# A change to a kernel

A Trainium2 kernel in Tile. Each change is traced through the code before it is run; then its result is given, and at the end why.

## The inputs

From the reference program:

~~~python
D_MODEL = 1024
BATCH = 1
SEQ = 512
DEPTH = 1
NSA_HEADS = 8
NSA_KV_GROUPS = 2
NSA_HEAD_DIM = 64
CMP_LEN = 32
CMP_STRIDE = 16
CMP_HIDDEN = 256
SEL_BLOCK = 64
SEL_TOPK = 16
WINDOW = 512
MLA_HEADS = 8
MLA_NOPE = 64
MLA_ROPE = 32
MLA_V = 64
MLA_Q_RANK = 384
MLA_KV_RANK = 256
ROPE_THETA = 10000.0
D_FF = 4 * D_MODEL
Q_BLOCK = 128
EPS = 1e-6
FORCE_BONUS = 1000.0
NSA_HG = NSA_HEADS // NSA_KV_GROUPS
NSA_Q_DIM = NSA_HEADS * NSA_HEAD_DIM
NSA_KV_DIM = NSA_KV_GROUPS * NSA_HEAD_DIM
IN_SPLITS = (NSA_Q_DIM, NSA_KV_DIM, NSA_KV_DIM, NSA_KV_DIM, NSA_KV_DIM, NSA_KV_DIM, NSA_KV_DIM,
             3 * NSA_HEADS, MLA_Q_RANK, MLA_KV_RANK, MLA_ROPE, D_MODEL, D_MODEL)
IN_DIM = sum(IN_SPLITS)
CHUNK = 64
D_MIX = D_MODEL
D_SSM = D_MIX // 2
D_ATT = D_MIX - D_SSM
SSM_GROUP = 16
N_SSM_GROUPS = D_SSM // SSM_GROUP
SSM_STATE = 64
HEAD_DIM = 64
N_HEADS = D_ATT // HEAD_DIM
LEFT_CHUNKS = 8
BAND = (LEFT_CHUNKS + 1) * CHUNK
MAX_REL = 128
D_IN = D_SSM + 3 * D_ATT
def setup_inputs(seed=0):
    out = dict(first_inputs(seed))
    for name, value in second_inputs(seed + 1).items():
        if name != "x":
            out[name + "_2"] = value
    return out
def setup_inputs(seed=0):
    import zlib
    import numpy as np
    out = dict(_drawn_inputs(seed))
    spreads = {}
    factors = {'b_ada': 2.714,
     'g_mix': 4.721,
     'pe_ck': 8.0,
     'pe_cv': 4.979,
     'g_cq': 8.0,
     'g_ckv': 7.012,
     'ssm_lam_re_2': 200.0,
     'ssm_b_glu_2': 8.0,
     'g_mlp': 3.154,
     'ssm_lam_im_2': 36.632,
     'ssm_log_dt_2': 39.904,
     'ssm_b_re_2': 50.344,
     'ssm_b_im_2': 50.88,
     'ssm_c_re_2': 50.616,
     'ssm_c_im_2': 50.36}
    for name, (base, spread) in spreads.items():
        noise = np.random.default_rng([zlib.crc32(name.encode()), seed]).standard_normal(out[name].shape)
        drawn = base * np.exp(spread * noise) if base else spread * noise
        out[name] = __import__('jax').numpy.asarray(drawn.astype(out[name].dtype))
    for name, factor in factors.items():
        out[name] = (out[name] * factor).astype(out[name].dtype)
    return out
~~~

## The kernel

This version passes the check below. Parts that the changes do not touch are left out, as marked.

~~~python
import numpy as np
from contextlib import ExitStack
import concourse.bass as bass
import concourse.tile as tile
from concourse import mybir
from concourse._compat import with_exitstack
F32 = mybir.dt.float32
F32R = mybir.dt.float32r
I32 = mybir.dt.int32
AF = mybir.ActivationFunctionType
OP = mybir.AluOpType
PSUM = bass.MemoryType.PSUM
DRAM = bass.MemoryType.DRAM
AX = mybir.AxisListType
T = 512
# ... lines 16 to 21 left out
for _name, _w in (("b_ada", 48), ("g_mix", 8), ("g_mlp", 8), ("g_final", 8), ("g_cq", 3), ("g_ckv", 2),
                  ("g_mix2", 8), ("g_ssm", 4), ("g_att", 4), ("g_ffn", 8), ("g_final2", 8), ("b_glu", 4),
                  ("d_skip", 4), ("c", 8), ("pe_k", 16), ("pe_v", 16), ("w_ck2", 256), ("w_cv2", 128),
                  ("rel0", 8)):
    VEC[_name] = (_n, _n + _w)
# ... lines 27 to 34 stand in the diff
        self.raw, self.hl = {}, {}
        self.nd = self.ns = 0
        self.done = -1
    def add(self, ap, split=True):
        self.src.append(ap)
        self.do_split.append(split)
        return len(self.src) - 1
    def dma(self, upto):
        while self.nd <= min(upto, len(self.src) - 1):
            i = self.nd
            t = self.praw.tile([128, self.src[i].shape[1]], F32, tag="wraw", name=f"wr{i}")
            self.nc.sync.dma_start(t, self.src[i])
            self.raw[i] = t
            self.nd += 1
    def split_next(self, limit):
        while self.ns <= limit and self.ns < len(self.src) and not self.do_split[self.ns]:
            self.ns += 1
        if self.ns > limit or self.ns >= len(self.src):
            return False
# ... lines 54 to 70 stand in the diff
        while self.ns <= i:
            if not self.split_next(i):
                break
    def get(self, i):
        return self.hl[i]
def merge(gens):
# ... lines 77 to 92 left out
def drain(g):
    for _ in g:
        pass
def chain(*gens):
    for g in gens:
        yield from g
@with_exitstack
def tile_kernel(ctx: ExitStack, tc: tile.TileContext, A, out):
    nc = tc.nc
    ctx.enter_context(tc.manual_schedule())
# ... lines 103 to 113 stand in the diff
    dr = pool("dr", 1, DRAM)
    uid = [0]
    def nm(s):
        uid[0] += 1
# ... lines 118 to 123 stand in the diff
        return smp.tile([128, n], F32, tag="sm", name=nm(name))
    def f(t):
        return t.bitcast(F32)
    def mm(o, l, r, start, stop):
        nc.tensor.matmul(o, l, r, start=start, stop=stop, skip_group_check=True)
    def dump(name, tiles):
        if name in DBG:
            for i, t in enumerate(tiles):
                nc.gpsimd.dma_start(DBG[name][i], t)
    act, dve, pe, gp = nc.scalar, nc.vector, nc.tensor, nc.gpsimd
# ... lines 134 to 137 left out
    def V(name):
        a, b = VEC[name]
        return vec[:, a:b]
    ones = cst.tile([128, 1], F32, name="ones")
# ... lines 142 to 144 left out
    mod = cst.tile([128, 48], F32, name="mod")
    ca = cst.tile([128, 32], F32, name="ca")
    def hilo(src, scale=None, bias=None, hi=None, lo=None, name="x"):
        h = slot(F32R, name + "h") if hi is None else hi
# ... lines 149 to 177 stand in the diff
        ms = small(4, "ms")
        dve.tensor_scalar(ms, p[:, 0:4], 1.0 / n, EPS, op0=OP.mult, op1=OP.add)
        r = small(4, "rs")
        gp.tensor_tensor(r, ms, mhalf[:, 0:4], op=OP.pow)
# ... lines 182 to 187 left out
    def rstd_sb(acc, n, tag="T"):
        p = spread(rstd_of(acc, n, tag), tag)
        R = slot(F32, "R")
        act.copy(R, p)
        return R
    jobs = []
# ... lines 194 to 205 stand in the diff
                    h, l = W.get(ids[k // kk])
                    c = (k % kk) * cols + m * 128
                    xh, xl = X[k]
                    mm(p, h[:, c:c + 128], xh, k == 0, False)
                    mm(p, h[:, c:c + 128], xl, False, False)
                    mm(p, l[:, c:c + 128], xh, False, k == nk - 1)
                    yield 0.65
# ... lines 213 to 218 stand in the diff
            X = xs()
            for t in range(4):
                p = bank(tag)
                ts = slice(t * 128, (t + 1) * 128)
                for k in range(nk):
                    h, l = W.get(ids[k // kk])
                    c = (k % kk) * n
                    xh, xl = X[k]
                    mm(p[:, :n], xh[:, ts], h[:, c:c + n], k == 0, False)
                    mm(p[:, :n], xl[:, ts], h[:, c:c + n], False, False)
                    mm(p[:, :n], xh[:, ts], l[:, c:c + n], False, k == nk - 1)
                    yield 0.65 * n / 512
                evac(t, p)
        jobs.append(Job(ids, gen, nk * 4))
        return len(jobs) - 1
    def raw_job(srcs, body, steps):
        ids = [W.add(s, False) for s in srcs]
        def gen():
            yield from body(ids)
        jobs.append(Job(ids, gen, steps))
        return len(jobs) - 1
# ... lines 240 to 247 stand in the diff
            todo = len(jobs[cur[0] + 1].pieces) if cur[0] + 1 < len(jobs) else 0
            done = 0
            for c in j.gen():
# ... lines 251 to 255 left out
            W.done = max(j.pieces)
            for i in j.pieces:
                if not W.do_split[i]:
                    W.raw.pop(i, None)
# ... lines 260 to 283 stand in the diff
        for j in range(8):
            mm(p[:, j:j + 1], acc[:, j * 128:(j + 1) * 128], ones, True, True)
        dve.tensor_tensor(mod[:, 8 * b:8 * b + 8], p[:, 0:8], V("b_ada")[:, 8 * b:8 * b + 8], op=OP.add)
        yield 1.7
    state = {}
    h1 = []
    DT = slot(F32, "DT")
    MK = slot(F32, "MK")
    CS = slot(F32, "CS")
    NBC = [slot(F32, "nbc") for _ in range(2)]
# ... lines 294 to 300 stand in the diff
                    src = bass.AP(tensor=s.tensor, offset=s.offset, ap=[list(s.ap[0]), [2, 16], [16, 31]])
                    d = FM[half * 64:(half + 1) * 64, :, g * 31:(g + 1) * 31]
                    if g:
                        act.copy(d, src)
# ... lines 305 to 309 left out
        def kcvc(m, p):
            comp["k" if m == 0 else "v"] = comp_flat(p, "k" if m == 0 else "v")
        def kskw(m, p):
            for g in range(2):
                kA, kL = slot(F32R, "kA"), slot(F32R, "kL")
                s = p[g * 64:(g + 1) * 64]
                o = (g * 64, (1 - g) * 64)
# ... lines 317 to 323 stand in the diff
                return qd(0)(0, p)
            tg = slot(F32, "tg")
            act.activation(tg[0:24], p[0:24], AF.Tanh, scale=0.5)
# ... lines 327 to 340 left out
            state["G"] = G
        def v(t, p):
# ... lines 343 to 349 stand in the diff
                for e in range(2):
                    state["q", 2 * (2 * i + m) + e] = q_parts(p, e, NSA_SCALE)
            return ev
        def qd(i):
            def ev(m, p):
                z = slot(F32, "zqd")
                act.copy(z, p)
                state["qd", i + m] = z
            return ev
        def gates(which, i):
# ... lines 360 to 373 stand in the diff
    wi = A["w_in"]
    def comp_mlp(which):
        def body(ids):
            FM = comp.pop(which)
            p = bank("S")
            pv = p[:, 0:124].rearrange("p (m n) -> p m n", m=2)
            for a in range(16):
                w = W.raw[ids[a // 4]]
                for m in range(2):
# ... lines 383 to 391 stand in the diff
            p2 = bank("S")
            if which == "k":
                w2 = V("w_ck2").rearrange("p (k c) -> p k c", k=2)
# ... lines 395 to 397 left out
                kA, kL = slot(F32R, "kcA"), slot(F32R, "kcL")
                gp.memset(f(kA)[:, 0:64], 0.0)
                gp.memset(f(kL)[:, 0:128], 0.0)
                kA = kA[:, 0:64].rearrange("p (g c) -> p g c", g=2)
# ... lines 402 to 408 left out
            else:
# ... lines 410 to 413 left out
                for g in range(2):
# ... lines 415 to 418 left out
                    for h in range(4):
                        r = slice(32 * h, 32 * h + 31)
                        act.activation(VC[r, h, 0:64], pg, AF.Copy, scale=0.5)
                        dve.scalar_tensor_tensor(VC[r, h, 64:128], pg, 0.5, f(VC)[r, h, 0:64], op0=OP.mult,
                                                 op1=OP.subtract)
                    state["VC", g] = VC
# ... lines 425 to 432 stand in the diff
    linV([wi[3, 0], wi[3, 1]], 4, 8, H1, z_evac("v"))
    z(4, z_evac("q")(0))
    z(5, z_evac("q")(1))
    j_att1 = len(jobs)
# ... lines 437 to 442 left out
    j_mla = len(jobs)
    cqs, ckvs = [], []
    def uv_evac(t, p):
        for half in range(2):
# ... lines 447 to 453 stand in the diff
        for e in range(2):
# ... lines 455 to 461 stand in the diff
    def uq_evac(j):
        def ev(m, p):
            q32, t2 = slot(F32, "q32"), slot(F32, "qt")
            act.activation(q32[0:64], p[0:64], AF.Copy, scale=MLA_SCALE)
            dve.scalar_tensor_tensor(q32[64:96], p[64:96], MLA_SCALE, CS[64:96], op0=OP.mult, op1=OP.mult)
            dve.scalar_tensor_tensor(t2[64:96], p[96:128], MLA_SCALE, CS[96:128], op0=OP.mult, op1=OP.mult)
# ... lines 468 to 486 stand in the diff
                ypart[i] = y
            else:
                dve.tensor_tensor(y, y, ypart.pop(i), op=OP.add)
                yhl.append(hilo(y, scale=0.5, name="y"))
# ... lines 491 to 517 stand in the diff
        q = slot(F32, "r2")
        dve.tensor_tensor(q, r, r, op=OP.mult)
        fh.append(hilo(q, name="f"))
# ... lines 521 to 550 left out
    def qk2_evac(j):
        def ev(m, p):
# ... lines 553 to 555 left out
            else:
                kl = slot(F32R, "k2l")
                for e in range(2):
                    kA = slot(F32R, "k2A")
# ... lines 560 to 566 stand in the diff
        def ev(t, p):
# ... lines 568 to 574 stand in the diff
        linT([w2[j, 0], w2[j, 1]], 4, 8, H3, u_evac(j))
    j_v2 = len(jobs)
    linV([w2[6, 0], w2[6, 1]], 4, 8, H3, v2_evac(0))
    linT([w2[2, 0], w2[2, 1]], 4, 8, H3, qk2_evac(0))
    j_att2 = len(jobs)
    linT([w2[3, 0], w2[3, 1]], 4, 8, H3, qk2_evac(1))
    linV([w2[7, 0], w2[7, 1]], 4, 8, H3, v2_evac(1))
    linT([w2[4, 0], w2[4, 1]], 4, 8, H3, qk2_evac(2))
# ... lines 583 to 589 stand in the diff
            t = slot(F32, "gt")
            act.activation(t, p, AF.Tanh, scale=0.5, bias=ca[:, 8 + i:9 + i])
            y = yg[i]
            dve.scalar_tensor_tensor(y, t, 1.0, y, op0=OP.add, op1=OP.mult)
            sss.add(y, 0.25)
        return ev
    for j in range(2):
        linT([A["w_glu"][j]], 4, 4, lambda: gl, glu_evac(j))
# ... lines 598 to 604 stand in the diff
            dve.tensor_tensor(x3[i], p, x2[i], op=OP.add)
            ss3.add(x3[i])
# ... lines 607 to 632 left out
    for c, nk in enumerate((8, 8, 6)):
# ... lines 634 to 640 left out
    class Unit:
        def __init__(self, passes, nb, gate, vst, O, first, last, fin):
            self.passes, self.nb, self.gate, self.vst = passes, nb, gate, vst
            self.O, self.first, self.last, self.fin_ = O, first, last, fin
            self.P, self.st = {}, {}
            self.pT = {}
        def qk(self, i):
            n = 128 * (i + 1)
            S = bank("S")
            ps_ = self.passes(i)
            for a, (l, r) in enumerate(ps_):
                mm(S[:, :n], l, r, a == 0, a == len(ps_) - 1)
            P = sbp.tile([128, n], F32, tag=f"sb{i}", name=nm("sb"))
            st = small(4, "st")
            dve.tensor_tensor_reduce(out=P, in0=S[:, :n], in1=self.nb()[:, 384 - 128 * i:512], scale=1.0,
                                     scalar=3e38, op0=OP.add, op1=OP.min, accum_out=st[:, 0:1])
            act.activation(P, P, AF.Exp, scale=-1.0, bias=st[:, 0:1], accum_out=st[:, 1:2])
            self.P[i], self.st[i] = P, st
            return max(107, 54 * (i + 1)) * len(ps_) / 1e3
        def sc(self, i):
            P, st = self.P[i], self.st.pop(i)
            dve.reciprocal(st[:, 2:3], st[:, 1:2])
            if self.gate is None:
                dve.tensor_scalar(P, P, st[:, 2:3], None, op0=OP.mult)
            else:
                dve.tensor_scalar(P, P, st[:, 2:3], self.gate(i), op0=OP.mult, op1=OP.mult)
        def tr(self, js):
# ... lines 668 to 670 left out
            for j in js:
                offs.append((j, c))
                for i in range(j, 4):
                    pe.transpose(p[:, c:c + 128], self.P[i][:, j * 128:(j + 1) * 128], ident)
# ... lines 675 to 681 stand in the diff
        def pv(self, js):
            cost = 0
            O = self.O()
            for j in js:
                h, l, c = self.pT.pop(j)
                n = 512 - 128 * j
                v = self.vst(j)
                mm(O[:, 128 * j:], v, h[:, c:c + n], self.first and j == 0, False)
                mm(O[:, 128 * j:], v, l[:, c:c + n], False, self.last and j == 3)
                cost += 2 * max(107, n * 0.42) / 1e3
            return cost
        def fin(self):
            if self.fin_ is not None:
# ... lines 695 to 732 stand in the diff
            obank[key] = bank("O")
        return obank[key]
    def o_fin(key, h, store, cb):
        def fn():
            O = obank.pop((key, h))
            d = 64 * (h % 2)
            if h % 2 == 0:
                store["o32"] = slot(F32, "o32")
# ... lines 741 to 776 stand in the diff
                try:
# ... lines 778 to 786 stand in the diff
        Sv = S.rearrange("p (i h c) -> p i h c", i=4, h=4)
        for i in range(4):
            for h in range(4):
                qA = state["q", 4 * g + h]
                cs = slice(128 * i, 128 * (i + 1))
# ... lines 792 to 796 left out
        dve.tensor_tensor(P, S, NBC[g], op=OP.add)
# ... lines 798 to 801 left out
        act.activation(P, P, AF.Exp, scale=-1.0)
# ... lines 803 to 816 left out
        units = []
# ... lines 818 to 842 left out
                def cb(o32):
                    o_nsa.append(hilo(o32, name="on"))
# ... lines 845 to 852 left out
    dump("pc", [f(state["pc", 0][0])])
    def nsa_stream():
        us = nsa_units()
        def pre(s):
# ... lines 857 to 880 stand in the diff
        for h in range(8):
            def passes(i, h=h):
                kH, kL = state["km", h]
                qh, ql = state["qm", h]
                cs = slice(128 * i, 128 * (i + 1))
                n = 128 * (i + 1)
                return [(qh[0:96, cs], kH[0:96, :n]), (ql[0:96, cs], kH[0:96, :n]), (qh[0:96, cs], kL[0:96, :n])]
            def cb(o32):
                o_mla.append(hilo(o32, name="om"))
            units.append(Unit(passes, lambda: MK, None,
# ... lines 891 to 906 stand in the diff
    dump("o_mla", [f(h) for h, _ in o_mla])
    go(run(j_out))
    dump("y", [f(h) for h, _ in yhl])
    while bgs:
# ... lines 911 to 917 left out
    yhl.clear()
    R1 = rstd_sb(ss1, 1024)
    dve.scalar_tensor_tensor(ca[:, 0:8], mod[:, 32:40], 1.0, V("g_mlp"), op0=OP.add, op1=OP.mult)
    for i in range(8):
# ... lines 922 to 927 stand in the diff
    rho8 = cst.tile([128, 16], F32, name="rho8")
    def ssm_pre():
        buf = [None, T]
# ... lines 931 to 1027 left out
        for half in range(2):
            C, S = slot(F32, "tC").rearrange("p (g c) -> p g c", g=8), slot(F32, "tS").rearrange("p (g c) -> p g c", g=8)
# ... lines 1030 to 1064 left out
        for o in range(4):
# ... lines 1066 to 1111 left out
            C, S = tabs[o // 2]
# ... lines 1113 to 1121 left out
    rb = cst.tile([8, 257], F32, name="rb")
# ... lines 1123 to 1128 left out
    go(run(j_b2), every=7.0)
# ... lines 1130 to 1149 left out
    R1 = slot(F32, "R")
    act.copy(R1, spread(r1))
    dve.tensor_tensor(ca[:, 16:24], V("g_final"), V("g_mix2"), op=OP.mult)
    for i in range(8):
# ... lines 1154 to 1159 stand in the diff
        dve.scalar_tensor_tensor(t, t, V("g_final")[:, i:i + 1], R1, op0=OP.mult, op1=OP.mult)
# ... lines 1161 to 1168 stand in the diff
        for w in range(5):
            t = slot(F32, "rec")
            gp.dma_start(t, srec[o, w])
            rec.append(t)
        tbs, (pcr, pci) = rec[0:2], rec[2:4]
        c4 = rec[4].rearrange("p (w g c) -> p w g c", w=2, g=4)
        C, S = c4[:, 0], c4[:, 1]
# ... lines 1176 to 1185 left out
        X = bank("T").rearrange("p (w g c) -> p w g c", w=2, g=4)
# ... lines 1187 to 1192 left out
        mk = lambda n: slot(F32, n)[:, 0:256].rearrange("p (g c) -> p g c", g=4)
# ... lines 1194 to 1211 left out
        c0, c1 = slice(0, 63), slice(1, 64)
# ... lines 1213 to 1243 left out
        act.activation(t, t, AF.Tanh, scale=0.7978845608028654)
        dve.scalar_tensor_tensor(y, t, 1.0, y, op0=OP.add, op1=OP.mult)
        yg[o] = y
        gl.append(hilo(y, scale=0.5, name="gl"))
        yield 0.0
    nb2 = {}
    def bias2(h):
        if h not in nb2:
            t = slot(F32, "nb2")
            e = es[h:h + 1]
            gp.dma_start(t[:, 256:512], bass.AP(tensor=e.tensor, offset=e.offset + 127, ap=[[383, 128], [1, 256]]))
            gp.tensor_scalar(t[:, 0:256], V("rel0")[:, h:h + 1].to_broadcast([128, 256]), -1.0, None, op0=OP.mult)
            gp.memset(t[0:64, 448:512], BIG)
# ... lines 1257 to 1263 stand in the diff
        for h in range(8):
            r = 64 * (h % 2)
            def passes(i, h=h, r=r):
                kA, kL = state["k2", h]
                qA = state["q2", h]
                cs = slice(128 * i, 128 * (i + 1))
                n = 128 * (i + 1)
                return [(qA[:, cs], kA[:, :n]), (qA[r:r + 64, cs], kL[r:r + 64, :n])]
            def cb(o32):
                y_att.append(o32)
                ssa.add(o32)
# ... lines 1275 to 1280 left out
        def pre(s):
            nb2.pop(s - 1, None)
            bias2(s)
            if s + 1 < 8:
                bias2(s + 1)
            while ("k2", s) not in state or ("V2", 3, s // 4) not in state:
                yield None
# ... lines 1288 to 1292 left out
    for key in list(state):
        if key[0] in ("q2", "k2", "V2"):
# ... lines 1295 to 1297 left out
    dve.tensor_scalar(ca[:, 24:28], V("g_ssm"), 0.25, None, op0=OP.mult)
    for src, ss, g in (([yg[i] for i in range(4)], sss, ca[:, 24:28]), (y_att, ssa, V("g_att"))):
        R = rstd_sb(ss, 512)
        for i in range(4):
# ... lines 1302 to 1307 stand in the diff
        gp.dma_start(x2[i], x2d[i])
    go(run(j_ffn))
    mixed.clear()
    dump("x3", [x3[i] for i in range(8)])
    R = rstd_sb(ss3, 1024)
    for i in range(8):
# ... lines 1314 to 1319 stand in the diff
    for i in range(8):
        t = slot(F32, "o")
        dve.scalar_tensor_tensor(t, x3[i], V("g_final2")[:, i:i + 1], R, op0=OP.mult, op1=OP.mult)
        (nc.sync if i % 2 else nc.scalar).dma_start(out[i], t)
def _tiles(w, kk, cols):
    K, N = w.shape
    return w.reshape(K // (128 * kk), kk, 128, N // cols, cols).transpose(3, 0, 2, 1, 4).reshape(
        N // cols, K // (128 * kk), 128, kk * cols)
def layout(inp):
    I = {k: np.asarray(v) for k, v in inp.items()}
    f32 = np.float32
    A = {}
# ... lines 1332 to 1354 left out
    A["cs"] = np.concatenate([np.zeros((64, T), f32), cos, cos, -sin, sin]).astype(f32)
    t = np.arange(T).reshape(4, 128).T[:, :, None, None]
    ce = (16 * np.arange(32) + 31)[None, None, None, :]
    sl = 2.0 ** -(np.arange(8).reshape(2, 4) + 1.0)
# ... lines 1359 to 1365 stand in the diff
    sw = lambda m: np.concatenate([m[..., 16:], m[..., :16]], -1)
    pad = np.zeros((1024, 40), f32)
    A["w_in"] = _tiles(np.concatenate([kc, vc, ks, kw, zg, pad, kr, sw(kr), qd[:, :128], vs, vw, q, qd[:, 128:], kvd,
                                       ga, gb], 1), 4, 256)
# ... lines 1370 to 1377 stand in the diff
    A["w_out"] = _tiles(I["w_out"][0], 4, 256)
    A["w_fc1"] = _tiles(I["w_fc1"][0], 4, 256)
    A["w_fc2"] = np.stack([_tiles(I["w_fc2"][0][1024 * i:1024 * i + 1024], 4, 256) for i in range(4)])
# ... lines 1381 to 1394 left out
    C = lambda m: B(m.transpose(0, 2, 1))
# ... lines 1396 to 1412 left out
~~~

## The check

Each version is built for the chip and then run in the instruction-level simulator with its race detector on. The run must end, and the outputs must be finite and agree with the reference within bounds. A version can fail by a data race, a semaphore race, a deadlock, NaN or inf, wrong values, a read of memory that it has not written, or a refusal by the build. The simulator fills memory that was never written with NaN and refuses most reads of bytes that still belong to an earlier tile. Tile gives a tile its slot at its first write; tiles of one tag take their slots in the order in which the code first writes them, while other ready work may be reordered; a deadlock over slots is found when the kernel is built.

## Change 1, to the kernel above

~~~diff
--- before.py
+++ after.py
@@ -27,8 +27,22 @@
     _n += _w
 NV = _n
 DBG = {}
+class Later:
+    def __init__(self):
+        self.q = []
+    def __call__(self, fn, *a, **kw):
+        self.q.append([0, fn, a, kw])
+    def tick(self, lag=1):
+        for e in self.q:
+            e[0] += 1
+        while self.q and self.q[0][0] >= lag:
+            _, fn, a, kw = self.q.pop(0)
+            fn(*a, **kw)
+    def flush(self):
+        self.tick(0)
 class Weights:
-    def __init__(self, nc, raw, hi, lo, rb, hb):
+    def __init__(self, nc, later, raw, hi, lo, rb, hb):
+        self.later = later
         self.nc, self.praw, self.phi, self.plo = nc, raw, hi, lo
         self.rb, self.hb = rb, hb
         self.src, self.do_split = [], []
@@ -54,17 +68,21 @@
         i = self.ns
         if i - self.hb > self.done:
             return False
+        if i >= self.nd:
+            self.later.flush()
         self.dma(i)
         nc, n = self.nc, self.src[i].shape[1]
         h = self.phi.tile([128, n], F32R, tag="whi", name=f"wh{i}")
         l = self.plo.tile([128, n], F32R, tag="wlo", name=f"wl{i}")
         r = self.raw.pop(i)
         nc.scalar.copy(h, r)
-        nc.vector.tensor_tensor(l, r, h.bitcast(F32), op=OP.subtract)
+        self.later(self.low, i, l, r, h)
         self.hl[i] = (h, l)
         self.ns += 1
+        return True
+    def low(self, i, l, r, h):
+        self.nc.vector.tensor_tensor(l, r, h.bitcast(F32), op=OP.subtract)
         self.freed(i)
-        return True
     def freed(self, i):
         self.dma(i + self.rb)
     def need(self, i):
@@ -103,11 +121,12 @@
     pool = lambda name, bufs, space=None: ctx.enter_context(
         tc.tile_pool(name=name, bufs=bufs, **({} if space is None else {"space": space})))
     cst = pool("cst", 1)
-    NA = 56
+    NA = 62
     ar = pool("ar", NA)
     RB, HB = 4, 4
-    W = Weights(nc, pool("wraw", RB), pool("whi", HB), pool("wlo", HB), RB, HB)
-    adap = pool("adap", 2)
+    later = Later()
+    W = Weights(nc, later, pool("wraw", RB), pool("whi", HB), pool("wlo", HB), RB, HB)
+    big = pool("big", 4)
     sbp = pool("sbp", 2)
     smp = pool("smp", 8)
     ps = pool("ps", 2, PSUM)
@@ -118,6 +137,8 @@
         return f"{s}_{uid[0]}"
     def slot(dt=F32, name="a"):
         return ar.tile([128, T], dt, tag="a", name=nm(name))
+    def wide(name):
+        return big.tile([128, 2 * T], F32, tag="b", name=nm(name))
     def bank(tag):
         return ps.tile([128, T], F32, tag=tag, name=nm(tag))
     def small(n, name="s"):
@@ -149,29 +170,32 @@
         l = slot(F32R, name + "l") if lo is None else lo
         if scale is not None:
             act.activation(h, src, AF.Copy, scale=scale)
-            dve.scalar_tensor_tensor(l, src, scale, f(h), op0=OP.mult, op1=OP.subtract)
+            later(dve.scalar_tensor_tensor, l, src, scale, f(h), op0=OP.mult, op1=OP.subtract)
         elif bias is not None:
             act.activation(h, src, AF.Identity, bias=bias)
-            dve.scalar_tensor_tensor(l, src, bias, f(h), op0=OP.add, op1=OP.subtract)
+            later(dve.scalar_tensor_tensor, l, src, bias, f(h), op0=OP.add, op1=OP.subtract)
         else:
             act.copy(h, src)
-            dve.tensor_tensor(l, src, f(h), op=OP.subtract)
+            later(dve.tensor_tensor, l, src, f(h), op=OP.subtract)
         return h, l
     class SumSq:
-        def __init__(self):
-            self.acc = None
-            self.pend = None
+        def __init__(self, n):
+            self.n, self.i, self.acc, self.last = n, 0, None, None
         def add(self, src, scale=None):
-            if self.acc is None:
-                self.acc = slot(F32, "ssacc")
-                act.activation(self.acc, src, AF.Square, **({} if scale is None else {"scale": scale}))
-                return
+            self.i += 1
             q = slot(F32, "ssq")
             act.activation(q, src, AF.Square, **({} if scale is None else {"scale": scale}))
-            dve.tensor_tensor(self.acc, self.acc, q, op=OP.add)
+            if self.acc is None:
+                self.acc = q
+            elif self.i < self.n:
+                dve.tensor_tensor(self.acc, self.acc, q, op=OP.add)
+            else:
+                self.last = q
         def total(self, p, c0):
             for i in range(4):
-                mm(p[:, c0 + i:c0 + i + 1], self.acc[:, i * 128:(i + 1) * 128], ones, True, True)
+                c = p[:, c0 + i:c0 + i + 1]
+                mm(c, self.acc[:, i * 128:(i + 1) * 128], ones, True, False)
+                mm(c, self.last[:, i * 128:(i + 1) * 128], ones, False, True)
     def rstd_of(acc, n, tag="T"):
         p = bank(tag)
         acc.total(p, 0)
@@ -194,12 +218,14 @@
     class Job:
         def __init__(self, pieces, gen, steps):
             self.pieces, self.gen, self.steps = pieces, gen, steps
-            self.last = None
-    def linT(srcs, kk, nk, xs, evac, mt=2, tag="mm"):
+            self.lazy = False
+    def linT(srcs, kk, nk, xs, evac, mt=2, tag="mm", first=None):
         ids = [W.add(s) for s in srcs]
         cols = mt * 128
         def gen():
             X = xs()
+            if first is not None:
+                first()
             for m in range(mt):
                 p = bank(tag)
                 for k in range(nk):
@@ -213,6 +239,25 @@
                 evac(m, p)
         jobs.append(Job(ids, gen, nk * mt))
         return len(jobs) - 1
+    def linT4(srcs, kk, nk, xs, evacs, tags=("mm", "mm", "O", "O"), pre=None):
+        ids = [W.add(s) for i in range(nk // kk) for s in (srcs[0][i], srcs[1][i])]
+        def gen():
+            p = [bank(t) for t in tags]
+            for k in range(nk):
+                if pre is not None:
+                    yield from pre(k)
+                xh, xl = xs()[k]
+                for m in range(4):
+                    h, l = W.get(ids[2 * (k // kk) + m // 2])
+                    c = (k % kk) * 256 + (m % 2) * 128
+                    mm(p[m], h[:, c:c + 128], xh, k == 0, False)
+                    mm(p[m], h[:, c:c + 128], xl, False, False)
+                    mm(p[m], l[:, c:c + 128], xh, False, k == nk - 1)
+                    yield 0.65
+            for m in range(4):
+                evacs[m // 2](m % 2, p[m])
+        jobs.append(Job(ids, gen, 4 * nk))
+        jobs[-1].lazy = pre is not None
     def linV(srcs, kk, nk, xs, evac, n=256, tag="mm"):
         ids = [W.add(s) for s in srcs]
         def gen():
@@ -240,8 +285,11 @@
     cur = [0]
     def run(upto):
         while cur[0] < upto:
+            later.flush()
             j = jobs[cur[0]]
-            W.need(max(j.pieces))
+            if not j.lazy:
+                W.need(max(j.pieces))
+                later.flush()
             nxt = [i for jj in jobs[cur[0] + 1:cur[0] + 3] for i in jj.pieces]
             lim = max(nxt) if nxt else -1
             cnt = 0
@@ -260,24 +308,20 @@
                     W.freed(i)
             cur[0] += 1
     cT = V("c")
-    def ada_block(b, eng, pl, q):
-        acc = adap.tile([128, 1024], F32, tag="adacc", name=nm("adacc"), bufs=1)
+    def ada_block(b):
+        acc = wide("adacc")
         w = {}
         def load(k):
-            w[k] = pl.tile([128, 1024], F32, tag="wraw" if pl is W.praw else "adaw", name=nm("adaw"))
-            q.dma_start(w[k], A["w_ada"][b, k])
+            w[k] = wide("adaw")
+            gp.dma_start(w[k], A["w_ada"][b - 2, k])
         load(0)
         for k in range(8):
             if k + 1 < 8:
                 load(k + 1)
             yield 0.0
-            if k == 0:
-                eng.tensor_scalar(acc, w[k], cT[:, k:k + 1], None, op0=OP.mult)
-            elif eng is gp:
-                gp.tensor_scalar(w[k], w[k], cT[:, k:k + 1], None, op0=OP.mult)
+            gp.tensor_scalar(w[k] if k else acc, w[k], cT[:, k:k + 1], None, op0=OP.mult)
+            if k:
                 gp.tensor_tensor(acc, acc, w[k], op=OP.add)
-            else:
-                eng.scalar_tensor_tensor(acc, w[k], cT[:, k:k + 1], acc, op0=OP.mult, op1=OP.add)
         yield 0.0
         yield 0.0
         p = bank("T")
@@ -294,7 +338,7 @@
     comp = {}
     def z_evac(kind):
         def comp_flat(p, which):
-            FM = sbp.tile([128, 16, 62], F32, tag="fm", name=nm("fm"), bufs=2)
+            FM = wide("fm")[:, 0:992].rearrange("p (a n) -> p a n", a=16)
             for half in range(2):
                 for g in range(2):
                     s = p[g * 64:(g + 1) * 64, half:half + 1]
@@ -317,7 +361,7 @@
                 for d in o:
                     act.copy(kA[d:d + 64], s)
                 for d in o:
-                    dve.tensor_tensor(kL[d:d + 64], s, f(kA)[g * 64:(g + 1) * 64], op=OP.subtract)
+                    later(dve.tensor_tensor, kL[d:d + 64], s, f(kA)[g * 64:(g + 1) * 64], op=OP.subtract)
                 state["k", m, g] = (kA, kL)
         def t8(m, p):
             if m == 1:
@@ -343,7 +387,7 @@
             VV = slot(F32R, "VV").rearrange("p (b e d) -> p b e d", b=4, e=2)
             pv = p[:, 0:256].rearrange("p (b d) -> p b d", b=4)
             act.copy(VV[:, :, 0, :], pv)
-            dve.tensor_tensor(VV[:, :, 1, :], pv, f(VV[:, :, 0, :]), op=OP.subtract)
+            later(dve.tensor_tensor, VV[:, :, 1, :], pv, f(VV[:, :, 0, :]), op=OP.subtract)
             state["V", t] = VV
         def q(i):
             def ev(m, p):
@@ -360,14 +404,15 @@
             def ev(m, p):
                 t = slot(F32, "tg")
                 act.activation(t, p, AF.Tanh, scale=0.5)
-                gp.dma_start(sig[which][2 * i + m], t)
+                nc.sync.dma_start(sig[which][2 * i + m], t)
             return ev
         return locals()[kind]
     def q_parts(p, e, scale):
         qA = slot(F32R, "qA")
         r, o = e * 64, (1 - e) * 64
         act.activation(qA[r:r + 64], p[r:r + 64], AF.Copy, scale=scale)
-        dve.scalar_tensor_tensor(qA[o:o + 64], p[r:r + 64], scale, f(qA)[r:r + 64], op0=OP.mult, op1=OP.subtract)
+        later(dve.scalar_tensor_tensor, qA[o:o + 64], p[r:r + 64], scale, f(qA)[r:r + 64], op0=OP.mult,
+              op1=OP.subtract)
         return qA
     sig = {w: dr.tile([8, 128, T], F32, name=f"sig_{w}") for w in "ab"}
     H1 = lambda: h1
@@ -383,9 +428,9 @@
                     c = (a % 4) * 256 + m * 128
                     mm(pv[:, m, :], w[:, c:c + 128], FM[:, a, :], a == 0 and m == 0, a == 15)
                 yield 0.43
-            t = small(124, "ct")
+            t = slot(F32, "ct")[:, 0:124]
             act.activation(t, p[:, 0:124], AF.Tanh, scale=0.5)
-            hs = small(124, "hs")
+            hs = slot(F32, "hs")[:, 0:124]
             dve.scalar_tensor_tensor(hs, t, 1.0, p[:, 0:124], op0=OP.add, op1=OP.mult)
             yield 0.0
             hv = hs.rearrange("p (m n) -> p m n", m=2)
@@ -425,8 +470,8 @@
             yield 0.8
         return body
     z = lambda j, ev: linT([wi[j, 0], wi[j, 1]], 4, 8, H1, ev)
-    z(0, z_evac("kcvc"))
-    z(1, z_evac("kskw"))
+    linT4([[wi[j, i] for i in range(2)] for j in range(2)], 4, 8, H1, [z_evac("kcvc"), z_evac("kskw")],
+          pre=lambda k: start_step(k))
     z(2, z_evac("t8"))
     raw_job([A["w_ck1"][i] for i in range(4)], comp_mlp("k"), 18)
     raw_job([A["w_cv1"][i] for i in range(4)], comp_mlp("v"), 18)
@@ -447,7 +492,7 @@
             VV = slot(F32R, "VM").rearrange("p (b e d) -> p b e d", b=4, e=2)
             pv = p[:, half * 256:(half + 1) * 256].rearrange("p (b d) -> p b d", b=4)
             act.copy(VV[:, :, 0, :], pv)
-            dve.tensor_tensor(VV[:, :, 1, :], pv, f(VV[:, :, 0, :]), op=OP.subtract)
+            later(dve.tensor_tensor, VV[:, :, 1, :], pv, f(VV[:, :, 0, :]), op=OP.subtract)
             state["VM", t, half] = VV
     def uk_evac(m, p):
         krh, krl = state["kr"]
@@ -455,7 +500,7 @@
             kH, kL = slot(F32R, "kmH"), slot(F32R, "kmL")
             s = p[e * 64:(e + 1) * 64]
             act.copy(kH[0:64], s)
-            dve.tensor_tensor(kL[0:64], s, f(kH)[0:64], op=OP.subtract)
+            later(dve.tensor_tensor, kL[0:64], s, f(kH)[0:64], op=OP.subtract)
             dve.tensor_copy(kH[64:96], f(krh)[64:96])
             dve.tensor_copy(kL[64:96], f(krl)[64:96])
             state["km", 2 * m + e] = (kH, kL)
@@ -468,19 +513,42 @@
             dve.tensor_tensor(q32[64:96], q32[64:96], t2[64:96], op=OP.add)
             qh, ql = slot(F32R, "qmh"), slot(F32R, "qml")
             act.copy(qh[0:96], q32[0:96])
-            dve.tensor_tensor(ql[0:96], q32[0:96], f(qh)[0:96], op=OP.subtract)
+            later(dve.tensor_tensor, ql[0:96], q32[0:96], f(qh)[0:96], op=OP.subtract)
             state["qm", 2 * j + m] = (qh, ql)
         return ev
     linV([A["w_uv"]], 2, 2, lambda: ckvs, uv_evac, n=512)
-    j_uk = linT([A["w_uk"]], 2, 2, lambda: ckvs, uk_evac, mt=4)
-    j_uq = [linT([A["w_uq"][j]], 3, 3, lambda: cqs, uq_evac(j)) for j in range(4)]
+    def mla_pair(j):
+        ids = [W.add(A["w_uqk"][j])]
+        def gen():
+            h, l = W.get(ids[0])
+            for m in (2, 0, 1):
+                p = bank("mm")
+                X, nk, c0, cols = (ckvs, 2, 768, 128) if m == 2 else (cqs, 3, 128 * m, 256)
+                for k in range(nk):
+                    c = c0 + k * cols
+                    xh, xl = X[k]
+                    mm(p, h[:, c:c + 128], xh, k == 0, False)
+                    mm(p, h[:, c:c + 128], xl, False, False)
+                    mm(p, l[:, c:c + 128], xh, False, k == nk - 1)
+                    yield 0.65
+                if m == 2:
+                    uk_evac(j, p)
+                else:
+                    uq_evac(j)(m, p)
+        jobs.append(Job(ids, gen, 8))
+    j_pair = len(jobs)
+    for j in range(4):
+        mla_pair(j)
     o_nsa, o_mla = [], []
-    ypart, yhl = {}, []
+    ypart, yhl, sgt, xrt = {}, [], {}, {}
+    def reload(store, key, src, name):
+        t = slot(F32, name)
+        nc.sync.dma_start(t, src)
+        store[key] = t
     def wo_evac(which, j):
         def ev(m, p):
             i = 2 * j + m
-            t = slot(F32, "sg")
-            gp.dma_start(t, sig[which][i])
+            t = sgt.pop((which, i))
             y = slot(F32, "y")
             dve.scalar_tensor_tensor(y, t, 1.0, p, op0=OP.add, op1=OP.mult)
             if which == "a":
@@ -491,27 +559,29 @@
         return ev
     j_wo = len(jobs)
     for j in range(4):
-        linT([A["w_o_nsa"][j]], 4, 4, lambda: o_nsa, wo_evac("a", j))
+        linT([A["w_o_nsa"][j]], 4, 4, lambda: o_nsa, wo_evac("a", j),
+             first=lambda j=j: [reload(sgt, ("a", i), sig["a"][i], "sg") for i in (2 * j, 2 * j + 1)])
     j_wob = len(jobs)
     for j in range(4):
-        linT([A["w_o_mla"][j]], 4, 4, lambda: o_mla, wo_evac("b", j))
+        linT([A["w_o_mla"][j]], 4, 4, lambda: o_mla, wo_evac("b", j),
+             first=lambda j=j: [reload(sgt, ("b", i), sig["b"][i], "sg") for i in (2 * j, 2 * j + 1)])
     x1 = {}
-    ss1 = SumSq()
+    ss1 = SumSq(8)
     def wout_evac(j):
         def ev(m, p):
             i = 2 * j + m
-            xr = slot(F32, "xr")
-            nc.gpsimd.dma_start(xr, A["xT"][i])
+            xr = xrt.pop(i)
             x1[i] = slot(F32, "x1")
             dve.scalar_tensor_tensor(x1[i], p, mod[:, 16 + i:17 + i], xr, op0=OP.mult, op1=OP.add)
             ss1.add(x1[i])
         return ev
     j_out = len(jobs)
     for j in range(4):
-        linT([A["w_out"][j, 0], A["w_out"][j, 1]], 4, 8, lambda: yhl, wout_evac(j))
+        linT([A["w_out"][j, 0], A["w_out"][j, 1]], 4, 8, lambda: yhl, wout_evac(j),
+             first=lambda j=j: [reload(xrt, i, A["xT"][i], "xr") for i in (2 * j, 2 * j + 1)])
     j_mlp = len(jobs)
     h2, fh = [], []
-    ssf, ssg = SumSq(), SumSq()
+    ssf, ssg = SumSq(8), SumSq(8)
     def fc1_evac(m, p):
         r = slot(F32, "r")
         act.activation(r, p, AF.Relu)
@@ -560,7 +630,7 @@
                     r, o = e * 64, (1 - e) * 64
                     act.copy(kA[r:r + 64], p[r:r + 64])
                     act.copy(kA[o:o + 64], p[r:r + 64])
-                    dve.tensor_tensor(kl[r:r + 64], p[r:r + 64], f(kA)[r:r + 64], op=OP.subtract)
+                    later(dve.tensor_tensor, kl[r:r + 64], p[r:r + 64], f(kA)[r:r + 64], op=OP.subtract)
                     state["k2", 2 * j + e] = (kA, kl)
         return ev
     def v2_evac(half):
@@ -568,7 +638,7 @@
             VV = slot(F32R, "V2").rearrange("p (b e d) -> p b e d", b=4, e=2)
             pv = p[:, 0:256].rearrange("p (b d) -> p b d", b=4)
             act.copy(VV[:, :, 0, :], pv)
-            dve.tensor_tensor(VV[:, :, 1, :], pv, f(VV[:, :, 0, :]), op=OP.subtract)
+            later(dve.tensor_tensor, VV[:, :, 1, :], pv, f(VV[:, :, 0, :]), op=OP.subtract)
             state["V2", t, half] = VV
         return ev
     for j in range(2):
@@ -583,7 +653,7 @@
     linT([w2[5, 0], w2[5, 1]], 4, 8, H3, qk2_evac(3))
     j_glu = len(jobs)
     gl, yg = [], {}
-    sss = SumSq()
+    sss = SumSq(4)
     def glu_evac(j):
         def ev(m, p):
             i = 2 * j + m
@@ -598,7 +668,7 @@
     j_out2 = len(jobs)
     mixed = []
     x3 = x2
-    ss3, ss4 = SumSq(), SumSq()
+    ss3, ss4 = SumSq(8), SumSq(8)
     def wout2_evac(j):
         def ev(m, p):
             i = 2 * j + m
@@ -675,7 +745,7 @@
                     c += 128
             h, l = slot(F32R, "ph"), slot(F32R, "pl")
             act.copy(h[:, :c], p[:, :c])
-            dve.tensor_tensor(l[:, :c], p[:, :c], f(h)[:, :c], op=OP.subtract)
+            later(dve.tensor_tensor, l[:, :c], p[:, :c], f(h)[:, :c], op=OP.subtract)
             for j, c0 in offs:
                 self.pT[j] = (h, l, c0)
             return 0.107 * (c // 128)
@@ -695,38 +765,34 @@
                 self.fin_()
     def pipeline(units, pre=None):
         n = len(units)
-        for s in range(n + 1):
-            a = units[s] if s < n else None
-            b = units[s - 1] if s else None
+        at = lambda i: units[i] if 0 <= i < n else None
+        for s in range(n + 2):
+            a, b, c = at(s), at(s - 1), at(s - 2)
             if a and pre:
                 yield from pre(s)
             if a:
                 yield a.qk(3)
+            if c:
+                yield c.pv([0])
             if b:
                 yield b.tr([0])
             if a:
                 yield a.qk(2)
+                a.sc(3)
+            if c:
+                yield c.pv([1, 2, 3])
+                c.fin()
             if b:
                 yield b.tr([1])
             if a:
-                a.sc(3)
                 yield a.qk(1)
-            if b:
-                yield b.pv([0])
-            if a:
                 a.sc(2)
-                yield a.qk(0)
             if b:
                 yield b.tr([2, 3])
             if a:
+                yield a.qk(0)
                 a.sc(1)
-            if b:
-                yield b.pv([1])
-            if a:
                 a.sc(0)
-            if b:
-                yield b.pv([2, 3])
-                b.fin()
     obank = {}
     def get_O(key):
         if key not in obank:
@@ -741,36 +807,75 @@
                 store["ot"] = slot(F32, "ot")
             o32, ot = store["o32"], store["ot"]
             act.copy(ot[d:d + 64], O[64:128])
-            dve.tensor_tensor(o32[d:d + 64], O[0:64], ot[d:d + 64], op=OP.add)
-            if h % 2 == 1:
-                cb(o32)
+            def add():
+                dve.tensor_tensor(o32[d:d + 64], O[0:64], ot[d:d + 64], op=OP.add)
+                if h % 2 == 1:
+                    cb(o32)
+            later(add)
         return fn
     for i in range(8):
         x1[i] = slot(F32, "xT")
-        nc.scalar.dma_start(x1[i], A["xT"][i])
-    nc.scalar.dma_start(DT, A["dt"])
-    nc.scalar.dma_start(MK, A["mk"])
-    nc.scalar.dma_start(CS, A["cs"])
-    for g in range(2):
-        nc.scalar.dma_start(NBC[g], A["nbc"][g])
-    ss0 = SumSq()
-    drain(ada_block(0, dve, W.praw, nc.sync))
+        nc.sync.dma_start(x1[i], A["xT"][i])
+    aw = {}
+    def ada0_load(j):
+        for i in range(4):
+            aw[j, i] = slot(F32, "aw")
+            nc.sync.dma_start(aw[j, i], A["w_ada0"][j, i])
+    def ada0(j):
+        acc = slot(F32, "aacc")
+        p = bank("S")
+        for k in range(5):
+            w = aw[j, k // 2][:, 256 * (k % 2):256 * (k % 2) + 256]
+            if k == 0:
+                dve.tensor_scalar(acc[:, 0:256], w, cT[:, 0:1], None, op0=OP.mult)
+            else:
+                dve.scalar_tensor_tensor(acc[:, 0:256], w, cT[:, k:k + 1], acc[:, 0:256], op0=OP.mult, op1=OP.add)
+        for m in range(2):
+            for k in range(5, 8):
+                c = 256 * (k % 2) + 128 * m
+                mm(p[:, m:m + 1], aw[j, k // 2][:, c:c + 128], cT[:, k:k + 1], k == 5, False)
+            mm(p[:, m:m + 1], acc[:, 128 * m:128 * m + 128], ones, False, True)
+        act.activation(mod[:, j:j + 1], p[:, 0:1], AF.Identity, bias=V("b_ada")[:, j:j + 1])
+        dve.scalar_tensor_tensor(ca[:, j:j + 1], p[:, 1:2], ca[:, 16 + j:17 + j], V("g_mix")[:, j:j + 1], op0=OP.add,
+                                 op1=OP.mult)
+    def h_tile(j):
+        t = x1.pop(j)
+        dve.scalar_tensor_tensor(t, t, ca[:, j:j + 1], R0, op0=OP.mult, op1=OP.mult)
+        h1.append(hilo(t, bias=mod[:, j:j + 1], name="h"))
+        later.flush()
+    ada0_load(0)
+    W.dma(1)
+    ada0_load(1)
+    dve.tensor_scalar(ca[:, 16:24], V("b_ada")[:, 8:16], 1.0, None, op0=OP.add)
+    dve.tensor_scalar(ca[:, 8:12], V("b_glu"), 0.5, None, op0=OP.mult)
+    ss0 = SumSq(8)
     for i in range(8):
         ss0.add(x1[i])
-    drain(ada_block(1, dve, W.praw, nc.sync))
-    W.dma(RB - 1)
     R0 = rstd_sb(ss0, 1024)
-    dve.scalar_tensor_tensor(ca[:, 0:8], mod[:, 8:16], 1.0, V("g_mix"), op0=OP.add, op1=OP.mult)
-    dve.tensor_scalar(ca[:, 8:12], V("b_glu"), 0.5, None, op0=OP.mult)
-    for i in range(8):
-        t = x1.pop(i)
-        dve.scalar_tensor_tensor(t, t, ca[:, i:i + 1], R0, op0=OP.mult, op1=OP.mult)
-        h1.append(hilo(t, bias=mod[:, i:i + 1], name="h"))
-    dump("h", [f(h) for h, _ in h1])
+    ada0(0)
+    h_tile(0)
+    W.need(1)
+    def start_step(k):
+        if k + 2 < 8:
+            ada0_load(k + 2)
+        if k == 1:
+            W.dma(3)
+        if k == 3:
+            W.need(3)
+        if k == 5:
+            for t, n in ((DT, "dt"), (MK, "mk"), (CS, "cs")):
+                nc.sync.dma_start(t, A[n])
+            for g in range(2):
+                nc.sync.dma_start(NBC[g], A["nbc"][g])
+        if k + 1 < 8:
+            ada0(k + 1)
+            h_tile(k + 1)
+        yield 0.0
     bgs = []
     def go(gen, every=5.0):
         acc = 0.0
         for c in gen:
+            later.tick()
             acc += c
             while acc >= every and bgs:
                 acc -= every
@@ -778,9 +883,25 @@
                     next(bgs[0])
                 except StopIteration:
                     bgs.pop(0)
+        later.flush()
+    go(run(3))
     for b in (2, 3, 4, 5):
-        bgs.append(ada_block(b, gp, adap, nc.gpsimd))
+        bgs.append(ada_block(b))
     go(run(j_att1))
+    def norm_small(n, base, g, dst):
+        s = SumSq(n)
+        for i in range(n):
+            s.add(state["qd", base + i])
+        yield 0.0
+        R = rstd_sb(s, 128 * n)
+        for i in range(n):
+            t = state.pop(("qd", base + i))
+            dve.scalar_tensor_tensor(t, t, g[:, i:i + 1], R, op0=OP.mult, op1=OP.mult)
+            dst.append(hilo(t, name="c"))
+        yield 1.2
+    def norms():
+        yield from norm_small(2, 3, V("g_ckv"), ckvs)
+        yield from norm_small(3, 0, V("g_cq"), cqs)
     def cmp_unit(g):
         kA, kL = state["kc"]
         S = bank("S")
@@ -857,24 +978,12 @@
             if s == 4:
                 yield from cmp_unit(1)
         yield from pipeline(us, pre)
-    go(merge([(nsa_stream(), 68.0), (run(j_mla), 104.0)]))
+    go(merge([(nsa_stream(), 68.0), (chain(run(j_mla - 2), norms(), run(j_pair)), 109.0)]))
     for key in list(state):
         if key == "kc" or isinstance(key, tuple) and key[0] in ("q", "k", "V", "VC", "pc"):
             state.pop(key)
     dump("o_nsa", [f(h) for h, _ in o_nsa])
     h1.clear()
-    def norm_small(n, base, g, dst):
-        s = SumSq()
-        for i in range(n):
-            s.add(state["qd", base + i])
-        R = rstd_sb(s, 128 * n)
-        for i in range(n):
-            t = state.pop(("qd", base + i))
-            dve.scalar_tensor_tensor(t, t, g[:, i:i + 1], R, op0=OP.mult, op1=OP.mult)
-            dst.append(hilo(t, name="c"))
-    norm_small(2, 3, V("g_ckv"), ckvs)
-    norm_small(3, 0, V("g_cq"), cqs)
-    go(run(j_uk))
     def mla_units():
         units = []
         ostore = {}
@@ -891,16 +1000,14 @@
                               lambda j, h=h: state["VM", j, h // 4][:, h % 4].rearrange("p e d -> p (e d)"),
                               lambda h=h: get_O(("m", h)), True, True, o_fin("m", h, ostore, cb)))
         return units
-    def mla_jobs():
-        yield from run(j_wob)
-    go(run(j_uq[0] + 1))
+    go(run(j_pair + 1))
     def mla_stream():
         us = mla_units()
         def pre(s):
             while ("qm", s) not in state:
                 yield None
         yield from pipeline(us, pre)
-    go(merge([(mla_stream(), 33.0), (run(j_wob), 33.0)]))
+    go(merge([(mla_stream(), 33.0), (run(j_wob), 36.0)]))
     for key in list(state):
         if key == "kr" or key[0] in ("km", "qm", "VM"):
             state.pop(key)
@@ -922,6 +1029,7 @@
         t = slot(F32, "ht")
         dve.scalar_tensor_tensor(t, x1[i], ca[:, i:i + 1], R1, op0=OP.mult, op1=OP.mult)
         h2.append(hilo(t, bias=mod[:, 24 + i:25 + i], name="h"))
+        later.tick(2)
     dump("h2", [f(h) for h, _ in h2])
     ktd = dr.tile([4, 128, 128], F32, name="ktd")
     srec = dr.tile([4, 5, 128, T], F32, name="srec")
@@ -1154,6 +1262,7 @@
         t = slot(F32, "ht")
         dve.scalar_tensor_tensor(t, x1[i], ca[:, 16 + i:17 + i], R2, op0=OP.mult, op1=OP.mult)
         h3.append(hilo(t, name="h"))
+        later.tick(2)
     x2d = dr.tile([8, 128, T], F32, name="x2d")
     for i in range(8):
         t = x1.pop(i)
@@ -1161,8 +1270,7 @@
         gp.dma_start(x2d[i], t)
         if "x2" in DBG:
             gp.dma_start(DBG["x2"][i], t)
-    tpool = ctx.enter_context(tc.tile_pool(name="ssmt", bufs=1))
-    TT = tpool.tile([128, 8, 128], F32, name="TT")
+    TT = wide("TT").rearrange("p (g n) -> p g n", g=8)
     gp.memset(TT, 0.0)
     def ssm(o):
         rec = []
@@ -1257,7 +1365,7 @@
             nb2[h] = t
         return nb2[h]
     y_att = []
-    ssa = SumSq()
+    ssa = SumSq(4)
     def att2_units():
         units = []
         ostore = {}
@@ -1302,6 +1410,7 @@
             t = slot(F32, "mx")
             dve.scalar_tensor_tensor(t, src[i], g[:, i:i + 1], R, op0=OP.mult, op1=OP.mult)
             mixed.append(hilo(t, name="mx"))
+            later.tick(2)
     dump("mixed", [f(h) for h, _ in mixed])
     for i in range(8):
         x2[i] = slot(F32, "x2")
@@ -1314,6 +1423,7 @@
         t = slot(F32, "ht")
         dve.scalar_tensor_tensor(t, x3[i], V("g_ffn")[:, i:i + 1], R, op0=OP.mult, op1=OP.mult)
         h4.append(hilo(t, name="h"))
+        later.tick(2)
     go(run(j_end))
     dump("x4", [x3[i] for i in range(8)])
     R = rstd_sb(ss4, 1024)
@@ -1359,7 +1469,9 @@
     nbc = np.stack([np.where((t >= ce) & (np.arange(32) < 31), sl[g][None, None, :, None] * (t - ce), BIG)
                     for g in range(2)])
     A["nbc"] = nbc.reshape(2, 128, 512).astype(f32)
-    A["w_ada"] = I["w_ada"][0].reshape(8, 128, 6, 1024).transpose(2, 0, 1, 3)
+    wa = I["w_ada"][0]
+    A["w_ada0"] = wa[:, :2048].reshape(4, 2, 128, 2, 8, 128).transpose(4, 0, 2, 1, 3, 5).reshape(8, 4, 128, 512)
+    A["w_ada"] = wa[:, 2048:].reshape(8, 128, 4, 1024).transpose(2, 0, 1, 3)
     w = I["w_in"][0]
     c = np.cumsum([0, 512, 128, 128, 128, 128, 128, 128, 24, 384, 256, 32, 1024, 1024])
     q, kc, vc, ks, vs, kw, vw, zg, qd, kvd, kr, ga, gb = (w[:, c[i]:c[i + 1]] for i in range(13))
@@ -1370,8 +1482,8 @@
     A["w_ck1"] = _tiles(I["w_ck1"][0], 4, 256)[0]
     A["w_cv1"] = _tiles(I["w_cv1"][0], 4, 256)[0]
     uq = I["w_uq"][0].reshape(384, 8, 96)
-    A["w_uq"] = _tiles(np.concatenate([uq, sw(uq[..., 64:])], -1).reshape(384, 1024), 3, 256)[:, 0]
-    A["w_uk"] = _tiles(I["w_uk"][0], 2, 512)[0, 0]
+    A["w_uqk"] = np.concatenate([_tiles(np.concatenate([uq, sw(uq[..., 64:])], -1).reshape(384, 1024), 3, 256)[:, 0],
+                                 _tiles(I["w_uk"][0], 2, 128)[:, 0]], -1)
     A["w_uv"] = _tiles(I["w_uv"][0], 2, 512)[0, 0]
     A["w_o_nsa"] = _tiles(I["w_o_nsa"][0], 4, 256)[:, 0]
     A["w_o_mla"] = _tiles(I["w_o_mla"][0], 4, 256)[:, 0]
~~~

### Trace

1. The diff in order:
- `Later`: a Python queue of postponed calls.
- `Weights`: the `wlo` subtract and `freed(i)` move into `low`, run through `later`.
- Pools: `NA` 56 to 62; `adap` gives way to `big` (4 × `[128,1024]`, tag `b`).
- `hilo` and the evacuation subtracts are postponed.
- `SumSq(n)` leaves the last square in `last`; `total` uses two matmuls per column.
- `linT` gains `first`; `linT4` opens banks `mm,mm,O,O`.
- `run` flushes; lazy jobs skip `need`.
- `ada_block` is GpSimd only; blocks 0 and 1 become `ada0(j)`.
- `FM`, `TT` move to `wide`; `ct`, `hs` to `slot`.
- `sig` writes and reloads go to `nc.sync`; `sgt`, `xrt` are loaded by `first`.
- `mla_pair` replaces the uk and uq jobs.
- `pipeline` becomes three stages; `o_fin` postpones its add.
- `norm_small` becomes a generator inside the NSA merge.
- Layout: `w_ada0`, `w_ada`, `w_uqk`.

2. `Later`. `tick()` adds 1 to each entry, then pops those with at least 1, so one tick empties everything queued before it. An entry added by a popped call has 0 and stays for the next tick. `flush` is `tick(0)` and also drains nested entries. `go` ticks after every yielded cost and flushes at its end; `run` flushes before each job. The hazard is a reader traced in the same segment as the queueing.

3. Weights, first trips. `W.dma(1)` loads pieces 0,1. `W.need(1)` copies `wh0`, `wh1` and queues two `low`s. The flush in `run` traces them: `freed(0)` gives `dma(4)`, `freed(1)` gives `dma(5)`, so raws 2..5 fill four slots after 0,1 had their last reader. By the end of `W.need(3)` at k=3 lows 2,3 have been queued, and `h_tile(4)` ends in `later.flush()`. Their first reader is k=4 (`2 * (4 // 4) + m // 2` = 2 or 3). Closed.

4. Do unsplit pieces still get loaded? Pieces are 0–3 (linT4), 4,5 (z2), 6–9 (ck1), 10–13 (cv1). Lows 4,5 give `dma(8)` and `dma(9)` before z2's matmuls end, so `W.raw[ids[a // 4]]` exists for ck1. After ck1, `freed(6..9)` loads 10–13. Piece 14 is held by `i - self.hb > self.done`: 10 > 9 until cv1 ends. If a raw is not loaded, `if i >= self.nd: self.later.flush()` runs first. Closed.

5. linT4 and `ada0`. `pre(0)` loads aw 2, makes h1[1]; matmul 0 reads h1[0] from `h_tile(0)`. k=6 skips the load and makes h1[7]; k=7 makes none. `ada0` takes an `S` bank, linT4 two `mm` and two `O`, the rstd `T`: two per tag. In `p`, column 0 is finished (k=5,6,7, then `ones`) before column 1's start. The Trainium skill's PSUM page says a start clears the bits of the whole bank and not the data, so column 0 keeps its sum. `total` likewise closes each column before opening the next.

6. The values. `w_ada0` becomes (j, i, p, kk, which, c), column `kk*256 + which*128 + c`; the code reads `256*(k%2)+128*m`. k 0..4 go through `acc` and `ones`, 5..7 by matmul: each once. `ca[:, 16:24]` holds 1 + bias before `ada0(0)` and is rewritten only for `g_mix2`. `mod[:, 8:16]` is no longer written; printed reads use columns 0–7, 16 and up. `w_ada[b - 2, k]` matches shape (4,8,128,1024).

7. `SumSq` counts. norm_small: 2 gives acc, last; 3 gives acc, add, last. ss0, ss1, ss3 have 8 adds; sss 4; ssa 4 (one per head pair). Adds to ssf, ssg, ss4 are left out.

8. `big`. FM k and FM v are first written in job 0. `go(run(3))` consumes FM k (job 2) before any `ada_block` starts. Then FM v, acc, w[k], w[k+1] make 4 of 4. Load k+1 is traced after the GpSimd work on w[k-1], so no wait points forward. The blocks run one at a time (`next(bgs[0])`). TT comes later.

9. SBUF in bytes: ar 62·2048 = 126976; weights 12·4096 = 49152; big 16384; sbp 2·5120 = 10240; sum 202752. The usable space is about 208 KiB, leaving about 10,000. Printed `vec` widths make 549 columns (2196), and `rb` 1028, `mod`, `ca`, `rho8` and an identity add under 2 KiB. `smp` was at most about 4 KiB and loses its 124-wide tiles. It fits on the printed lines; some constants are left out.

10. Slots of `ar`. Does `aw`, never popped, hold 32 slots? Release depends on accessors: `Unit.P` is likewise never popped in the printed lines while `sb{i}` has two buffers and many units run. So `aw` holds about 8. In the NSA merge near the norms: h1 16, remaining q, k, V and VC about 12, DT, MK, CS and kr about 5, pc about 2, o_nsa about 6, pT about 8, o32/ot 2, normed tiles up to 10. That is about 61, tight. The exact interleave depends on `merge` and gate lines left out, so no excess can be shown. In the MLA phase, pairs arrive as units release heads, which stays lower.

11. Pipeline. `sc(0)` of unit s precedes `tr([0])` at s+1; `pv` comes at s+2 after a yield, so the pT lows are traced. sb tags: unit s writes `sb3` after unit s-2's last `tr` at s-1, so two live. `c.fin()` queues the O read, flushed at the next yield or the end of `go`, before a third O bank is needed. The nested `hilo` from `cb` waits one more tick; consumers are jobs behind a flush.

12. Postponed reads of `mm` banks: after `evac(0)` the next bank is the second buffer, and the next yield traces the subtract before a third is written. linT4's four evacuations are flushed at job 1's start.

13. Can a consumer in a merged stream see `state` before the low part? `qm` at the end of a pair is followed by `run`'s next flush, as wo jobs follow. For `k2` heads 6,7, the last job before `j_glu` may end `run` without a further yield; if `merge` then steps a waiting attention stream, `kL[r:r + 64, :n]` could be traced before its write. The merge call (lines 1288–1292) and `merge` (77–92) are left out, so this stays possible and unproved.

14. `mla_pair`: `w_uqk` has 768 + 256 = 1024 columns, matching `c0=768, cols=128` and `128*m, 256`. `uk_evac(j,p)` gives km 2j, 2j+1, and m=2 runs first. Norms run before the uv job in `chain(...)`; the qd jobs are assumed among those before `j_mla - 2`, lines left out.

15. DMA on sync: `sig` write and reload are tracked through `dr`. Each `first` loads exactly the two keys that the evac pops. The DMA page's warning that one queue does not order dependent DMAs is met by Tile's semaphores.

16. Weighing: indices, flags, banks and the deferred writes on printed paths close. The riskiest access is the matmul read of a postponed low part; `later.tick()` in `go` and `later.flush()` in `run` close it wherever the lines are printed. Residual doubt is the slot peak and step 13. The forecast is a pass.

Verdict before the run: it passes the check (chance of passing: 66 in 100).

### Result

The version read memory that it had not written, or went out of bounds.

~~~text
RuntimeError: Attempt to read data for sbuf tensor k2l_1589_9536 (id: 1576) accessed memory that's potentially conflicting with
  - rec_1516_9150 (line 139, id: 1516)
  - pl_1551_9334 (line 139, id: 1543)
~~~

## Trying a fix

Step 13 found it: `k2l_1589_9536` is `kl` from `qk2_evac`, read in bytes of `rec_1516_9150` and `pl_1551_9334` because its postponed subtract was untraced. Flushing once `pre` sees its keys covers every merge order; the MLA `pre` has the same gap.

~~~diff
--- before.py
+++ after.py
@@ -1007,4 +1007,5 @@
             while ("qm", s) not in state:
                 yield None
+            later.flush()
         yield from pipeline(us, pre)
     go(merge([(mla_stream(), 33.0), (run(j_wob), 36.0)]))
@@ -1394,4 +1395,5 @@
             while ("k2", s) not in state or ("V2", 3, s // 4) not in state:
                 yield None
+            later.flush()
         yield from pipeline(us, pre)
     go(run(j_v2))
~~~

`pipeline` calls `a.qk(3)` directly after `pre`, so both halves of `kl` are traced before any matmul of that unit reads them. No tile is added; a few VectorE subtracts are only traced earlier, and their inputs are already traced. VectorE's order shifts slightly. The remaining doubt is a second fault after this attention phase, or a reader in a left-out line. Chance of passing: 85 in 100.

The patched version passed the check.

The run confirms that the subtract recorded before `qk(3)` removes the refused read; the patched version was not run on a chip. It cures the fault and gives up only some postponement at each `pre`. No run tested the MLA hunk alone, and "the MLA `pre` has the same gap" is false on the printed lines: after each pair, `run(j_wob)` goes on to a job and flushes, and inside a pair the next yield brings the tick in `go`, as long as the left-out `merge` hands that cost on. A flush at the end of `run` would be another place to mend, but it was not run.

## Why change 1 failed

The deciding rule is Tile's: dependencies follow recorded order, so a matmul recorded before a tile's write gets no wait on that write. Before the change, `qk2_evac` recorded the subtract directly ahead of `state["k2", 2 * j + e] = (kA, kl)`, so the key could not announce an unwritten tile. A chip would be harmed too: the matmul would add leftover bytes to the scores (not run).

The trace in hindsight. Step 13 reached the right line, `kL[r:r + 64, :n]`, and the likely moment, the end of `run`, but left it "possible and unproved". Step 16 then let `later.tick()` in `go` and `later.flush()` in `run` stand as the closing lines. Neither stands between the end of the last job and the next step of the other stream inside one merge.

Whether `merge` steps the other stream without yielding is left out, so certainty was not available, but the printed `pre(s)` and `pipeline` had no flush of their own, and the forecast of a pass needed more doubt.

The byte total 202752 in step 9 and the 549 columns recount correctly.

To carry over. When a write is postponed but the key that announces its tile is published at once, check on every path to a consumer that a tick or a flush records the write before the read is recorded, above all after a producer's last yield. A flush between the poll and the read is one way to ensure it; a flush in the producer before the consumer is stepped is another.
